# A change to a kernel

A Trainium2 kernel in Tile. Each change is traced through the code before it is run; then its result is given, and at the end why.

## The inputs

From the reference program:

~~~python
D_MODEL = 1024
BATCH = 1
SEQ = 1024
DEPTH = 2
GLA_HEADS = 4
GLA_DK = 64
GLA_DV = 128
GLA_GATE_RANK = 16
GLA_TAU = 16.0
GLA_CHUNK = 64
MLA_HEADS = 4
MLA_NOPE = 128
MLA_ROPE = 64
MLA_V = 128
MLA_Q_RANK = 256
MLA_KV_RANK = 128
ROPE_THETA = 10000.0
ATTN_BLOCK = 128
D_GLA = GLA_HEADS * GLA_DV
D_MLA = MLA_HEADS * MLA_V
D_MIX = D_GLA + D_MLA
D_FF = 4 * D_MODEL
N_MOD = 6
RMS_EPS = 1e-6
IN_SIZES = (GLA_HEADS * GLA_DK, GLA_HEADS * GLA_DK, D_GLA, D_GLA, GLA_GATE_RANK,
            MLA_Q_RANK, MLA_KV_RANK, MLA_ROPE)
D_IN = sum(IN_SIZES)
DEPTH_2 = 1
CHUNK = 64
EPS = 1e-6
D_MIX_2 = D_MODEL
HEAD_DIM = 64
A_WIDTH = 3 * D_MIX_2 // 8
A_HEADS = A_WIDTH // HEAD_DIM
A_BLOCK = 128
B_WIDTH = 3 * D_MIX_2 // 8
B_HEADS = B_WIDTH // HEAD_DIM
CONV_WIDTH = 4
LRU_C = 8.0
C_WIDTH = D_MIX_2 - A_WIDTH - B_WIDTH
C_GROUP_DIM = 16
C_GROUPS = C_WIDTH // C_GROUP_DIM
C_STATE = 64
OFF_A_U = 0
OFF_A_V = OFF_A_U + A_WIDTH
OFF_B_X = OFF_A_V + A_WIDTH
N_GROUPS = 4
TOP_K = 2
def setup_inputs(seed=0):
    out = dict(first_inputs(seed))
    for name, value in second_inputs(seed + 1).items():
        if name != "x":
            out[name + "_2"] = value
    return out
def setup_inputs(seed=0):
    import zlib
    import numpy as np
    out = dict(_drawn_inputs(seed))
    spreads = {}
    factors = {'gla_out_norm': 5.075,
     'q_a_norm': 8.0,
     'kv_a_norm': 7.131,
     'q_norm_nope': 8.0,
     'k_norm_nope': 8.0,
     'q_norm_rope': 8.0,
     'k_norm_rope': 8.0,
     'norm_mix_g_2': 4.18,
     'a_v_norm_g_2': 8.0,
     'a_spatial_b_2': 8.0,
     'b_conv_b_2': 4.822,
     'b_rg_b_2': 8.0,
     'b_ig_b_2': 8.0,
     'c_a_re_2': 8.0,
     'c_glu_b_2': 8.0,
     'mix_out_norm_g_2': 5.119,
     'norm_ffn_g_2': 4.619,
     'router_group_b_2': 7.712,
     'router_expert_b_2': 23.343,
     'final_norm_g_2': 8.302}
    for name, (base, spread) in spreads.items():
        noise = np.random.default_rng([zlib.crc32(name.encode()), seed]).standard_normal(out[name].shape)
        drawn = base * np.exp(spread * noise) if base else spread * noise
        out[name] = jnp.asarray(drawn.astype(out[name].dtype))
    for name, factor in factors.items():
        out[name] = (out[name] * factor).astype(out[name].dtype)
    return out
~~~

## The kernel

This version passes the check below. Parts that the changes do not touch are left out, as marked.

~~~python
import numpy as np
from contextlib import ExitStack
import concourse.bass as bass
import concourse.tile as tile
from concourse import mybir
F32 = mybir.dt.float32
F32R = mybir.dt.float32r
I32 = mybir.dt.int32
AF = mybir.ActivationFunctionType
OP = mybir.AluOpType
AX = mybir.AxisListType
PSUM = bass.MemoryType.PSUM
DRAM = bass.MemoryType.DRAM
D = 1024
S = 1024
HALF = 512
EPS = 1e-6
NT = 8
# ... lines 19 to 21 left out
def host_constants():
# ... lines 23 to 26 left out
    for m in GLA_LEVELS:
        up = np.arange(128)[np.arange(128) % (2 * m) >= m]
        same = (p[:, None] // (2 * m)) == (p[None, :] // (2 * m))
        lv.append((same & (p[:, None] % (2 * m) < m))[:, up])
# ... lines 31 to 43 left out
class Base:
    def __init__(self, nc, tc, ctx, I):
        self.nc, self.tc, self.ctx, self.I = nc, tc, ctx, I
        e = ctx.enter_context
        self.cp = e(tc.tile_pool(name="cp", bufs=1))
        self.sb = e(tc.tile_pool(name="sb", bufs=1))
        self.pp = e(tc.tile_pool(name="pp", bufs=1, space=PSUM))
        self.dr = e(tc.tile_pool(name="dr", bufs=1, space=DRAM))
        self.cnt = {"X": 8, "Y": 8, "Z": 8, "M": 8, "e": 1, "t2": 4, "tg": 7, "a2": 4, "rl": 3, "bt": 4, "wr": 2, "wh": 2, "wl": 2}
        self.pcnt = {"ps": 4, "pS": 3, "pO": 1}
        self.R = ("X", "Y", "Z", "M")
# ... lines 55 to 59 left out
    def pg(self, tag, shape=(128, 1024), dt=F32):
        return self.sb.tile(list(shape), dt, tag=tag, name=self.nm(tag), bufs=self.cnt[tag])
    def t2(self, tag="t2", shape=(128, 512), dt=F32):
        return self.pg(tag, shape, dt)
    def ps(self, tag="ps", shape=(128, 512), dt=F32):
        return self.pp.tile(list(shape), dt, tag=tag, name=self.nm(tag), bufs=self.pcnt[tag])
    def small(self, tag, shape, dt=F32, bufs=4):
        return self.sb.tile(list(shape), dt, tag=tag, name=self.nm(tag), bufs=bufs)
    def const(self, name, shape, dt=F32):
        return self.cp.tile(list(shape), dt, tag=name, name=name)
    def load_const(self, name, src, shape, dt=F32, eng=None):
        t = self.const(name, shape, dt)
        (eng or self.nc.scalar).dma_start(t, src)
        return t
    def mm(self, out, lhsT, rhs, start=True, stop=True):
        self.nc.tensor.matmul(out, lhsT, rhs, start=start, stop=stop)
    def mm3(self, out, terms):
        n = len(terms)
        for i, (wh, wl, xh, xl) in enumerate(terms):
            self.mm(out, wh, xh, start=(i == 0), stop=False)
            self.mm(out, wh, xl, start=False, stop=False)
            self.mm(out, wl, xh, start=False, stop=(i == n - 1))
# ... lines 82 to 87 left out
    def act(self, *a, **k):
        if self.tab is None:
# ... lines 90 to 94 left out
        self.tab_ins.append(r.ins)
        return r
    def split(self, src, hi, lo):
        self.nc.scalar.activation(hi, src, AF.Copy)
        self.nc.vector.tensor_sub(lo, src, hi)
    def wpage(self, pieces, a, b, eng=None):
        raw = self.pg("wr", (128, a, b))
        for sel, src in pieces:
            self.last_w = (eng or self.nc.sync).dma_start(sel(raw) if sel else raw, src)
        hi, lo = self.pg("wh", (128, a, b), F32R), self.pg("wl", (128, a, b), F32R)
        self.split(raw, hi, lo)
        return hi, lo
    def wcols(self, w, c0, n=128):
        k = w.shape[0] // 128
        return self.wpage([(None, w[:, c0:c0 + n].rearrange("(k p) c -> p k c", p=128))], k, n)
    def rinv(self, psum, n, out, u=None):
        nc = self.nc
        if u is not None:
            self.act(u, psum, AF.Ln, scale=1.0 / n, bias=self.eps)
            self.act(u, u, AF.Exp, scale=-0.5)
            nc.scalar.activation(out, u, AF.Square)
            nc.vector.scalar_tensor_tensor(out, psum, n * EPS, out, op0=OP.add, op1=OP.mult)
            nc.vector.tensor_scalar(out, out, -0.5 / n, 1.5, op0=OP.mult, op1=OP.add)
            nc.vector.tensor_mul(out, out, u)
            return
        self.act(out, psum, AF.Ln, scale=1.0 / n, bias=self.eps)
        self.act(out, out, AF.Exp, scale=-0.5)
    def setup_consts(self):
        nc = self.nc
        I = self.I
        self.ident = self.load_const("ident", I["k_ident"], (128, 128))
        self.ones = self.const("ones", (128, 128))
        nc.vector.memset(self.ones, 1.0)
        self.eps = self.const("eps", (128, 1))
        nc.vector.memset(self.eps, EPS)
        self.one = self.ones[:, 0:1]
    def sigmoid_(self, out, x):
        self.act(out, x, AF.Exp, scale=-1.0)
        self.act(out, out, AF.Ln, bias=self.one)
        self.act(out, out, AF.Exp, scale=-1.0)
class Block1(Base):
    def setup_block1(self):
        nc = self.nc
        self.hmask = self.const("hmask", (128, 2))
        self.hbias = self.const("hbias", (128, 2))
        for a in range(2):
            for r in range(2):
                rs = slice(64 * r, 64 * r + 64)
                nc.vector.memset(self.hmask[rs, a:a + 1], 1.0 if a == r else 0.0)
                nc.vector.memset(self.hbias[rs, a:a + 1], 0.0 if a == r else -1e4)
# ... lines 145 to 150 stand in the diff
        g = nc.gpsimd
        for l, d in enumerate(self.lc):
            t = self.const(f"cols{l}", (128, 10))
            c = 0
            for n, s, k in (("qa", "q_a_norm", 2), ("kva", "kv_a_norm", 1), ("qn", "q_norm_nope", 1), ("kn", "k_norm_nope", 1),
                            ("go", "gla_out_norm", 1), ("bg", "b_gate", 2)):
                d[n] = t[:, c:c + k]
                g.dma_start(d[n], I[s][l].rearrange("(k p) -> p k", p=128))
                c += k
            for n, s in (("qr", "q_norm_rope"), ("kr", "k_norm_rope")):
                d[n] = t[:, c:c + 1]
                for i in range(2):
                    g.dma_start(t[64 * i:64 * i + 64, c:c + 1], I[s][l].rearrange("(p k) -> p k", k=1))
                c += 1
        self.rot = self.load_const("rot", I["k_rot"], (128, 128), eng=g)
        self.dup = self.load_const("dup", I["k_dup"], (128, 128), eng=g)
        self.blk = self.load_const("blk", I["k_blk"], (128, 128), eng=g)
        lv = self.t2("tg", (128, 7, 64))
# ... lines 169 to 171 left out
        self.causal = self.load_const("causal", I["k_causal"], (128, 128), eng=g)
    def cond(self):
        nc, I = self.nc, self.I
# ... lines 175 to 178 left out
    def ada_bias(self, l):
        nc = self.nc
        br = self.t2("rl", (48, 128))
# ... lines 182 to 185 left out
    def ada_steps(self, l, js, tags=("wr",)):
        nc, I = self.nc, self.I
        mod = self.lc[l]["mod"]
        for j in js:
            p = self.ps("pO")
            for q in range(2):
                c0 = j * 1024 + q * 512
                acc = self.t2("rl")
                for k4 in range(4):
                    raw = self.pg(tags[k4 % len(tags)], (128, 2, 512))
                    nc.sync.dma_start(raw, I["w_ada"][l, k4 * 256:k4 * 256 + 256, c0:c0 + 512].rearrange("(k p) c -> p k c", p=128))
                    for i in range(2):
                        kt = 2 * k4 + i
                        c = self.cnd[:, kt:kt + 1]
                        if kt == 0:
                            nc.vector.tensor_scalar_mul(acc, raw[:, i, :], c)
                        else:
                            nc.vector.scalar_tensor_tensor(acc, raw[:, i, :], c, acc, op0=OP.mult, op1=OP.add)
# ... lines 204 to 207 left out
            nc.vector.scalar_tensor_tensor(m, p[:, 0:8], 1.0 if j in (1, 4) else 0.0, m, op0=OP.add, op1=OP.add)
    def modc(self, l, j, kt):
        return self.lc[l]["mod"][:, 8 * j + kt:8 * j + kt + 1]
    def load_x(self):
        nc, I = self.nc, self.I
        x = I["x"][0]
        self.x = [self.pg(self.R[0]) for _ in range(NT)]
        for hf in range(2):
            rows = []
            for i in range(4):
                r = self.pg(self.R[3])
                t = hf * 4 + i
                nc.scalar.dma_start(r, x[t * 128:t * 128 + 128, :])
                rows.append(r)
            for kt in range(NT):
                p = self.ps()
                for i in range(4):
                    nc.tensor.transpose(p[:, 128 * i:128 * i + 128], rows[i][:, kt * 128:kt * 128 + 128], self.ident)
                dst = self.x[kt][:, hf * HALF:hf * HALF + HALF]
                nc.scalar.activation(dst, p, AF.Copy)
                self.x_done(kt, hf, False, nc.gpsimd)
            self.norm_half(hf, *self.adaptive(0, 0))
        with self.tc.issue_after(self.last_lo.ins):
            for kt in range(NT):
                nc.gpsimd.dma_start(self.xd[kt], self.x[kt])
            for dst, src in zip((self.snd, self.csd), self.rope_sc):
                for i in range(2):
                    nc.gpsimd.dma_start(dst[:, HALF * i:HALF * i + HALF], src[i])
    def x_done(self, kt, hf, spill, eng=None):
        nc = self.nc
        x = self.x[kt][:, hf * HALF:hf * HALF + HALF]
        if spill:
            nc.gpsimd.dma_start(self.xd[kt][:, hf * HALF:hf * HALF + HALF], x)
        if kt == 0:
            self.sq = [self.t2("bt")]
            nc.scalar.activation(self.sq[0], x, AF.Square)
            return
        sq = self.t2()
        nc.scalar.activation(sq, x, AF.Square)
        if kt < NT - 1:
            (eng or nc.vector).tensor_add(self.sq[0], self.sq[0], sq)
        else:
            self.sq.append(sq)
    def norm_half(self, hf, s1, sh):
        nc = self.nc
        hs = slice(hf * HALF, hf * HALF + HALF)
        p = self.ps("pS")
        for i, t in enumerate(self.sq):
            self.mm(p, self.ones, t, start=(i == 0), stop=(i == 1))
        r = self.t2()
        self.rinv(p, D, r)
        if hf == 0:
            self.h = [None, None]
        self.h[hf] = []
        for kt in range(NT):
            pg = self.pg(self.R[1 + hf], dt=F32R)
            hi, lo = pg[:, 0:HALF], pg[:, HALF:]
            a = self.t2()
            nc.vector.scalar_tensor_tensor(a, self.x[kt][:, hs], s1(kt), r, op0=OP.mult, op1=OP.mult)
            if sh is None:
                nc.scalar.activation(hi, a, AF.Copy)
                (nc.gpsimd if kt % 2 else nc.vector).tensor_sub(lo, a, hi)
            elif kt % 2:
                nc.scalar.activation(a, a, AF.Identity, bias=sh(kt))
                nc.scalar.activation(hi, a, AF.Copy)
                self.last_lo = nc.gpsimd.tensor_sub(lo, a, hi)
            else:
                nc.scalar.activation(hi, a, AF.Identity, bias=sh(kt))
                nc.vector.scalar_tensor_tensor(lo, a, sh(kt), hi, op0=OP.add, op1=OP.subtract)
            self.h[hf].append((hi, lo))
    def adaptive(self, l, j):
        return lambda kt: self.modc(l, j + 1, kt), lambda kt: self.modc(l, j, kt)
    def rope_tables(self):
        nc, I = self.nc, self.I
        pi = self.pg("wl", dt=I32)
        nc.gpsimd.dma_start(pi, I["positions"].to_broadcast([128, 1024]))
        fr = self.load_const("freq", I["k_freq"], (128, 1), eng=nc.gpsimd)
        ang = self.pg("wl")
# ... lines 286 to 302 left out
        hs = [slice(0, HALF), slice(HALF, S)]
# ... lines 304 to 308 left out
        for i in range(2):
            last = nc.scalar.activation(cs[i], k[:, hs[i]], AF.Sin, scale=-1.0, bias=hp)
# ... lines 311 to 316 left out
    def proj(self, page, hf, p, m=128):
        wh, wl = page
        self.mm3(p, [(wh[:, kt, :m], wl[:, kt, :m], *self.h[hf][kt]) for kt in range(NT)])
# ... lines 320 to 327 left out
    def mixer(self, l, side=None):
        nc, I = self.nc, self.I
# ... lines 330 to 332 left out
        HS = [slice(0, HALF), slice(HALF, S)]
        def aside(n):
            if side is not None:
                for _ in range(n):
                    with self.tc.issue_after(self.last_w.ins):
                        next(side, None)
        wk = w.rearrange("(k p) c -> p k c", p=128)
        tga = [None, None]
        raw = [[None, None] for _ in range(3)]
        def low_units(hf):
# ... lines 343 to 349 left out
            for i, c0 in enumerate((1552, 1680, 1808)):
                page = self.wcols(w, c0)
# ... lines 352 to 360 left out
        def qk_units(T):
            for dst, c00, sc in ((gq, 0, 0.125), (gk, 256, 1.0)):
                page = self.wcols(w, c00 + 128 * T)
# ... lines 364 to 375 left out
        bt = [[None, None], [None, None]]
        def norms(hf):
            for srcs, dh, dl, gain, n in (((raw[0][hf], raw[1][hf]), mqh, mql, lc["qa"], 256),
                                          ((raw[2][hf],), [mkh], [mkl], lc["kva"], 128)):
                p = self.ps("pS")
                for i, t in enumerate(srcs):
                    sq = self.t2()
# ... lines 383 to 390 left out
        def decays(hf):
            wg = self.t2("rl", (128, 256))
            nc.gpsimd.dma_start(wg[64:80], I["w_gate_up"][l])
            for T in range(2):
                p = self.ps("pS")
# ... lines 396 to 404 left out
                for c in range(4):
                    cc = slice(128 * c, 128 * c + 128)
# ... lines 407 to 410 left out
        def pe_units():
            ppe = self.wpage([(lambda r, k=k: r[:, k, :].rearrange("p (h c) -> p h c", c=64), wq[:, k, :, 128:192]) for k in range(2)], 2, 256)
            for hf in range(2):
# ... lines 414 to 416 left out
                for i in range(2):
                    cc = slice(128 * i, 128 * i + 128)
# ... lines 419 to 435 left out
                    p = self.ps("pS")
# ... lines 437 to 444 left out
        for _ in low_units(0):
# ... lines 446 to 450 left out
        def gv_units(hf):
            accs = [self.ps() for _ in range(4)]
            for k2 in range(4):
                wh, wl = self.wpage([(None, w[k2 * 256:k2 * 256 + 256, 512:1024].rearrange("(k p) c -> p k c", p=128))], 2, 512)
                for i in range(4):
                    ts = slice(i * 128, i * 128 + 128)
                    for j in range(2):
                        kt = 2 * k2 + j
                        hi, lo = self.h[hf][kt]
# ... lines 460 to 472 left out
        def gla_in(hf, T):
            while ("qk", T) not in ready:
                yield
            hs = HS[hf]
# ... lines 477 to 482 left out
            for a in range(2):
                p = self.ps("pS")
                for c in range(4):
                    cc = slice(128 * c, 128 * c + 128)
# ... lines 487 to 490 left out
            for li, m in enumerate(GLA_LEVELS):
# ... lines 492 to 499 left out
                for a in range(2):
                    nc.scalar.activation(Rq[:, a, :].rearrange("p (n m) -> p n m", m=m), Pv[:, :, 1, :], AF.Exp, scale=1.0 / 16,
                                         bias=self.hbias[:, a:a + 1])
                nc.scalar.activation(Pv[:, :, 0, :], Pv[:, :, 0, :], AF.Exp, scale=1.0 / 16)
                eng = nc.gpsimd if li % 2 else nc.vector
# ... lines 505 to 507 left out
                p = self.ps("pS")
                for c in range(4):
                    self.mm(p[:, 128 * c:128 * c + 128].rearrange("p (a t) -> p a t", a=2), P[:, 128 * c:128 * c + 128], Rq[:, :, 64 * c:64 * c + 64])
                for a in range(2):
                    dst = att[a].rearrange("p (c n u m) -> p c n u m", c=4, u=2, m=m)[:, :, :, 1, :]
                    src = p.rearrange("p (c a n m) -> p c a n m", c=4, a=2, m=m)[:, :, a, :, :]
# ... lines 514 to 516 left out
        def gla_out(hf, T):
            while ("gv", hf) not in ready:
                yield
            hs = HS[hf]
# ... lines 521 to 531 left out
            pkd = self.ps("pS")
# ... lines 533 to 541 left out
            for cp in range(2):
                po = self.ps("pS" if cp else "pO")
                for c in (2 * cp, 2 * cp + 1):
                    t = hf * 4 + c
                    cc = slice(128 * c, 128 * c + 128)
# ... lines 547 to 552 left out
                        pst = self.ps("pS", (128, 128))
# ... lines 554 to 561 left out
                sq = self.t2("tg")
                nc.scalar.activation(sq, po, AF.Square)
                pss = self.ps("pS")
# ... lines 565 to 572 left out
        def go_units():
            for e in range(4):
                page = self.wcols(w, 1024 + 128 * e)
# ... lines 576 to 588 left out
        live = [True]
# ... lines 590 to 594 left out
        def gla_gate(head, hf):
            if hf == 0:
                mh[head], ml[head] = self.pg(X, dt=F32R), self.pg(X, dt=F32R)
            o, sg = self.t2("rl"), self.t2("rl")
            nc.gpsimd.dma_start(o, self.god[head][:, HS[hf]])
            nc.gpsimd.dma_start(sg, self.sgd[head][:, HS[hf]])
            nc.gpsimd.tensor_mul(o, o, sg)
            self.split(o, mh[head][:, HS[hf]], ml[head][:, HS[hf]])
        def mla_steps():
            pkv = self.wpage([(None, I["w_kv_up"][l].rearrange("p (a c) -> p a c", a=1))], 1, 1024)
            pqn = self.wpage([(lambda r, k=k: r[:, k, :].rearrange("p (h c) -> p h c", c=128), wq[:, k, :, 0:128]) for k in range(2)], 2, 512)
# ... lines 606 to 608 left out
            for t in range(8):
                ts = slice(128 * t, 128 * t + 128)
                p = self.ps()
                self.mm3(p, [(mkh[:, ts], mkl[:, ts], kvh[:, :, 128:256], kvl[:, :, 128:256])])
                nc.scalar.activation(mv[t // 2][:, (t % 2) * 512:(t % 2) * 512 + 512], p, AF.Copy)
# ... lines 614 to 618 left out
            def mla_up(head):
# ... lines 620 to 622 left out
                for hf in range(2):
                    for dst, gain, terms in (
                        (qn, lc["qn"], [(pqn[0][:, k, 128 * head:128 * head + 128], pqn[1][:, k, 128 * head:128 * head + 128],
                                         mqh[k][:, HS[hf]], mql[k][:, HS[hf]]) for k in range(2)]),
                        (kn, lc["kn"], [(kvh[:, head, 0:128], kvl[:, head, 0:128], mkh[:, HS[hf]], mkl[:, HS[hf]])])):
                        p = self.ps()
                        self.mm3(p, terms)
                        sq = self.t2()
                        nc.scalar.activation(sq, p, AF.Square)
                        pss = self.ps()
                        self.mm(pss, self.ones, sq)
                        r = self.t2()
                        self.rinv(pss, 128, r, sq)
                        nc.vector.scalar_tensor_tensor(dst[:, HS[hf]], p, gain, r, op0=OP.mult, op1=OP.mult)
# ... lines 637 to 640 left out
            def attn_a(head, qb):
                qn, kn = ups[head]
                hb = slice(64 * (head % 2), 64 * (head % 2) + 64)
                qp = qpe[head // 2]
                qs = slice(128 * qb, 128 * qb + 128)
# ... lines 646 to 649 left out
                for bi in range(nb):
                    n = min(512, nk - 512 * bi)
                    ks = slice(512 * bi, 512 * bi + n)
                    p = self.ps("ps" if live[0] else "pS")
# ... lines 654 to 658 left out
                    banks.append((p, n))
# ... lines 660 to 662 left out
                for bi, (p, n) in enumerate(banks):
                    pr = self.t2("t2" if live[0] else "tg")
                    nc.scalar.activation(pr[:, :n], p[:, :n], AF.Exp, scale=scale, bias=st[:, 2:3], accum_out=st[:, 3 + bi:4 + bi])
                    prs.append((pr, n))
# ... lines 667 to 670 left out
            def attn_b(head, qb, state_):
                prs, st = state_
                if qb % 4 == 0:
                    outs[head] = self.ps("pS" if live[0] else "pO"), self.t2("t2" if live[0] else "tg")
                out, on = outs[head]
                oc = slice(128 * (qb % 4), 128 * (qb % 4) + 128)
                for bi, (pr, n) in enumerate(prs):
# ... lines 678 to 683 left out
                    else:
                        nc.scalar.activation(pts[:, :n], pt[:, :n], AF.Copy)
# ... lines 686 to 688 left out
                nc.scalar.activation(on[:, oc], out[:, oc], AF.Copy, scale=st[:, 5:6])
                if qb % 4 == 3:
# ... lines 691 to 697 left out
                    self.split(pt, mh[i][:, HS[hf]], ml[i][:, HS[hf]])
# ... lines 699 to 701 left out
            for i, it in enumerate(items):
# ... lines 703 to 706 left out
                queue.append((*it, attn_a(*it)))
# ... lines 708 to 710 left out
                    gla_gate(*gates.pop(0))
                yield
            for q in queue:
                attn_b(*q)
            assert not live[0]
            for g in gates:
                gla_gate(*g)
        self.weave((chain(qk_units(1), gv_units(0), pe_units(), gv_units(1), go_units(), mla_steps()), NB_), (gla_steps(), NA), (ropes(), 1))
        aside(1000)
        self.x = [self.pg(H1) for _ in range(NT)]
        self.R = (H1, W, X, H0)
        mixed = [[(mh[k][:, HS[hf]], ml[k][:, HS[hf]]) for k in range(8)] for hf in range(2)]
        for hf in range(2):
            for ct in range(8):
                wh, wl = self.wcols(I["w_out"][l], 128 * ct)
                xo = self.t2("rl")
                nc.gpsimd.dma_start(xo, self.xd[ct][:, HS[hf]])
                p = self.ps()
# ... lines 729 to 788 stand in the diff
    c["k_e16"] = np.tile(np.eye(16, dtype=np.float32), (2, 1))
    return c
class Block2(Block1):
    def setup_block2(self):
        nc, I = self.nc, self.I
        g = nc.gpsimd
        d = self.c2 = {}
        col = lambda a, n: a.rearrange("(k p) -> p k", p=128)
        t = self.const("cols2", (128, 33))
        c = 0
        for n, s, k in (("nm", "norm_mix_g_2", 8), ("vg", "a_v_norm_g_2", 3), ("cb", "b_conv_b_2", 3),
                        ("rb", "b_rg_b_2", 3), ("ib", "b_ig_b_2", 3), ("lam", "b_lambda_2", 3),
                        ("mo", "mix_out_norm_g_2", 8), ("gb", "c_glu_b_2", 2)):
            d[n] = t[:, c:c + k]
            g.dma_start(d[n], I[s][0].rearrange("(k p) -> p k", p=128))
            c += k
        t = self.const("c2cw", (128, 3, 4))
        for k in range(4):
            g.dma_start(t[:, :, k], I["b_conv_w_2"][0, k].rearrange("(t p) -> p t", p=128))
        d["cw"] = t
        d["R"] = self.const("c2R", (128, 8))
        dd = self.s5d = {}
        for n in ("xr", "xi", "yr", "yi", "pc", "ps"):
            dd[n] = self.dr.tile([128, 8, 128], F32, tag="s5" + n, name="s5" + n)
        dd["k"] = self.dr.tile([16, 16, 240], F32, tag="s5k", name="s5k")
        dd["m"] = self.dr.tile([128, 16, 128], F32, tag="s5m", name="s5m")
    def norm2(self):
        return lambda kt: self.c2["nm"][:, kt:kt + 1], None
    def s5_prep(self):
        nc, I = self.nc, self.I
        V, G, ACT = nc.vector, nc.gpsimd, nc.scalar
        dq = nc.gpsimd
        W = self.t2("tg", (128, 64, 8))
# ... lines 822 to 826 left out
        are, aim, dt = new(), new(), new()
# ... lines 828 to 833 left out
        def exp_tanh(dst, src, scale, tmp, tmp2):
            self.act(tmp, src, AF.Tanh, scale=scale)
            V.tensor_scalar(tmp2, tmp, -1.0, 1.0, op0=OP.mult, op1=OP.add)
            V.reciprocal(tmp2, tmp2)
            V.scalar_tensor_tensor(dst, tmp, 1.0, tmp2, op0=OP.add, op1=OP.mult)
        exp_tanh(dt, dt, 1.0 / 16, u, v)
        for _ in range(3):
            V.tensor_mul(dt, dt, dt)
        al, be = new(), new()
        V.tensor_mul(al, are, dt)
        V.tensor_mul(be, aim, dt)
        En, T1, T2 = new(9), new(9), new(9)
        for n in range(9):
            V.tensor_scalar_mul(En[:, n, :], al, float(n))
        exp_tanh(En, En, 0.5, T1, T2)
        V.tensor_copy(self.c2["R"], En[:, 8, :])
# ... lines 850 to 853 left out
        for cst in self.two_pi:
            V.scalar_tensor_tensor(be, u, -cst, be, op0=OP.mult, op1=OP.add)
        pic = float(np.float32(3.1415925))
        V.tensor_scalar(be, be, -pic, pic, op0=OP.max, op1=OP.min)
        pr, pi = T1, T2
# ... lines 859 to 862 left out
        self.act(pr[:, 1, :], u, AF.Sin, scale=-1.0, bias=self.hp)
        def cmul_steps(dr, di, ar, ai, br, bi, tmp, eng):
            eng.tensor_mul(dr, ar, br)
            eng.tensor_mul(tmp, ai, bi)
            yield
            eng.tensor_sub(dr, dr, tmp)
            eng.tensor_mul(di, ar, bi)
            yield
            eng.tensor_mul(tmp, ai, br)
            eng.tensor_add(di, di, tmp)
# ... lines 873 to 885 left out
        lr, li = T1, T2
# ... lines 887 to 902 left out
        bb = self.t2("tg", (128, 2, 8, 16))
        braw = self.t2("tg", (128, 2, 8, 16))
        for i, s in enumerate(("c_b_re_2", "c_b_im_2")):
            for a in range(2):
                dq.dma_start(braw[64 * a:64 * a + 64, i], I[s][0].rearrange("(t a) p c -> a p t c", a=2)[a])
        tmp = self.t2("tg", (128, 8, 16))
# ... lines 909 to 911 left out
        ct = self.t2("tg", (128, 2, 8, 16))
        yield
        cv = self.t2("tg", (128, 2, 2, 128))
        for i, s in enumerate(("c_c_re_2", "c_c_im_2")):
# ... lines 916 to 920 left out
        for i in range(2):
            for th in range(2):
                nc.tensor.transpose(p[:, 256 * i + 128 * th:256 * i + 128 * th + 128], cv[:, i, th], self.ident)
            for a in range(2):
                rs = slice(64 * a, 64 * a + 64)
# ... lines 926 to 930 left out
        kps = [self.ps("pS", (32, 512)) for _ in range(2)]
# ... lines 932 to 936 left out
        for th in range(2):
            T0 = 4 * th
            full = (128, 4, 8, 16)
            xr, xi, t1 = self.t2("bt", full), self.t2("bt", full), self.t2("bt", full)
# ... lines 941 to 951 left out
            t1 = self.t2("bt", full)
# ... lines 953 to 974 left out
        for th in range(2):
            kt = self.t2("bt", (128, 4, 128))
# ... lines 977 to 989 left out
        for th in range(2):
            T0 = 4 * th
            c, s, t1 = (self.t2("bt", (128, 4, 128)) for _ in range(3))
            V.memset(c[:, :, 0:1], 1.0)
            V.memset(s[:, :, 0:1], 0.0)
            wr, wi = self.small("dec", (128, 4), bufs=8), self.small("dec", (128, 4), bufs=8)
# ... lines 996 to 998 left out
            while n < 128:
# ... lines 1000 to 1004 left out
                if n < 64:
                    w2r, w2i, w3 = (self.small("dec", (128, 4), bufs=8) for _ in range(3))
                    cmul(w2r, w2i, wr, wi, wr, wi, w3, V)
                    wr, wi = w2r, w2i
# ... lines 1009 to 1014 left out
    def s5_x(self, w):
        nc = self.nc
        xt = [self.pg(self.R[3], (128, 8, 8, 16)) for _ in range(2)]
        raw = [self.pg(self.R[3]) for _ in range(2)]
        for gi in range(2):
            page = self.wcols(w, 1536 + 128 * gi)
# ... lines 1021 to 1024 left out
        for gi in range(2):
            for q in range(2):
                p = self.ps("pS")
                for j in range(4):
                    src = raw[gi].rearrange("p (k s) -> p s k", s=8)[:, 4 * q + j, :]
                    nc.tensor.transpose(p[:, 128 * j:128 * j + 128], src, self.ident)
                for j in range(4):
                    src = p[:, 128 * j:128 * j + 128].rearrange("p (g c) -> p g c", c=16)
# ... lines 1033 to 1038 left out
    def s5(self, xt, th):
        nc, I = self.nc, self.I
        V, G, ACT = nc.vector, nc.gpsimd, nc.scalar
# ... lines 1042 to 1050 left out
            p = self.ps("pS")
# ... lines 1052 to 1058 left out
        ub = [self.ps("pS") for _ in range(2)]
# ... lines 1060 to 1065 left out
        vr, vi, t1, t2 = (self.t2("tg") for _ in range(4))
# ... lines 1067 to 1072 left out
        wr, wi = self.t2("tg"), self.t2("tg")
        for T in range(4):
            cc = slice(128 * T, 128 * T + 128)
            R = self.c2["R"][:, T0 + T:T0 + T + 1].to_broadcast([128, 128])
# ... lines 1077 to 1080 left out
        dr, di = sr[:, :, 1:128], si[:, :, 1:128]
        G.memset(sr[:, :, 0:1], 0.0)
        G.memset(si[:, :, 0:1], 0.0)
        t1, t2 = self.t2("tg"), self.t2("tg")
# ... lines 1085 to 1095 left out
            p = self.ps("pS")
# ... lines 1097 to 1104 left out
    def s5_gelu(self, ytm):
        nc = self.nc
        V, ACT = nc.vector, nc.scalar
# ... lines 1108 to 1110 left out
        for s4 in range(2):
            p = self.ps("pS")
            for j in range(4):
                src = ytm[:, 4 * s4 + j].rearrange("p t a c -> p (t a c)")
                nc.tensor.transpose(p[:, 128 * j:128 * j + 128], src, self.ident)
            dst = yt.rearrange("p (k s) -> p s k", s=8)[:, 4 * s4:4 * s4 + 4, :]
            src = p.rearrange("p (s k) -> p s k", k=128)
# ... lines 1118 to 1122 left out
    def s5_glu(self, yc):
        nc, I = self.nc, self.I
# ... lines 1125 to 1127 left out
        for hf in range(2):
            hs = slice(HALF * hf, HALF * hf + HALF)
            for j in range(2):
                p = self.ps("pS")
# ... lines 1132 to 1138 left out
    def lru_prep(self):
        nc = self.nc
        V, ACT = nc.vector, nc.scalar
        lam = self.c2["lam"]
        W = self.const("c2lw", (128, 4, 3))
        s, z, z2, p = (W[:, i, :] for i in range(4))
        V.tensor_scalar_mul(p, lam, -1.0)
        V.tensor_tensor(s, lam, p, op=OP.max)
# ... lines 1147 to 1157 left out
        V.scalar_tensor_tensor(p, p, 2.0, s, op0=OP.mult, op1=OP.add)
        V.tensor_scalar_mul(p, p, -8.0)
        self.c2["rate"] = p
    def mixer2_load(self):
        nc, I = self.nc, self.I
# ... lines 1163 to 1172 left out
        for q in range(2):
            raw = self.t2("tg", (128, 3, 128))
            g.dma_start(raw, I["a_spatial_w_2"][0, 3 * q:3 * q + 3].rearrange("h i j -> i h j"))
            p = self.ps("pS")
# ... lines 1177 to 1187 left out
    def lru_gates(self, bx, gt):
        nc = self.nc
        V, G, ACT = nc.vector, nc.gpsimd, nc.scalar
        d = self.c2
        out = []
        for j in range(3):
# ... lines 1194 to 1205 left out
            for hf, xc in enumerate(xcs):
                hs = slice(HALF * hf, HALF * hf + HALF)
                i = self.t2("tg")
                for x, (t, bias) in enumerate(((r[:, hs], "rb"), (i, "ib"))):
                    p = self.ps("pS")
# ... lines 1211 to 1216 left out
    def lru_scan(self, bx, rt):
        nc = self.nc
        V, G, ACT = nc.vector, nc.gpsimd, nc.scalar
        for j, (rp, thp) in enumerate(rt):
            prev = 0.0
            for hf in range(2):
                hs = slice(HALF * hf, HALF * hf + HALF)
                r, th, i = rp[:, hs], thp[:, hs], bx[j][:, hs]
                self.act(r, r, AF.Exp, scale=self.c2["rate"][:, j:j + 1])
                sq = self.t2()
# ... lines 1227 to 1235 left out
    def sgu_sum(self, vt, hf):
        ss = self.ps("pO")
        for j in range(3):
            sq = self.t2()
# ... lines 1240 to 1242 left out
    def sgu(self, vt, hf):
        nc = self.nc
        V, G, ACT = nc.vector, nc.gpsimd, nc.scalar
        hs = slice(HALF * hf, HALF * hf + HALF)
# ... lines 1247 to 1253 left out
            p = self.ps("pS")
# ... lines 1255 to 1264 left out
            p = self.ps("pS")
# ... lines 1266 to 1270 left out
    def group_norm(self, tiles, k0, hf):
        nc = self.nc
        hs = slice(HALF * hf, HALF * hf + HALF)
        ss = self.ps("pS")
        for j, t in enumerate(tiles):
            sq = self.t2()
# ... lines 1277 to 1285 left out
    def mixer2(self):
        nc, I = self.nc, self.I
        V, G, ACT = nc.vector, nc.gpsimd, nc.scalar
        A, B, C, W = self.R
        w = I["w_in_2"][0]
        HS = [slice(0, HALF), slice(HALF, S)]
        GELU, LNEXP = "gelu_apprx_tanh_and_others", "natural_log_exp_and_others"
        def proj3(dst, c0, act, fn, hfs=(0, 1)):
# ... lines 1294 to 1320 left out
        for hf in range(2):
# ... lines 1322 to 1325 left out
        for hf in range(2):
# ... lines 1327 to 1339 left out
        for hf in range(2):
# ... lines 1341 to 1366 left out
class Block3(Block2):
    def setup_block3(self):
        nc, I = self.nc, self.I
# ... lines 1370 to 1378 left out
        nc, I = self.nc, self.I
# ... lines 1380 to 1383 left out
        self.before = pack[:, 0:128]
# ... lines 1385 to 1394 left out
        wr = self.wrt = pack[:, 160:320].rearrange("p (k e) -> p k e", e=20)
# ... lines 1396 to 1412 left out
        nc, I = self.nc, self.I
        V, ACT = nc.vector, nc.scalar
        hs = slice(HALF * hf, HALF * hf + HALF)
        p = self.ps()
        for kt in range(8):
# ... lines 1418 to 1425 left out
                p = self.ps("pS")
# ... lines 1427 to 1442 left out
    def moe_route(self):
        nc, I = self.nc, self.I
        V, G, ACT = nc.vector, nc.gpsimd, nc.scalar
        A, B, C, W = self.R
        keep = ("ga0", "ga1")
# ... lines 1448 to 1465 left out
        w4 = self.rt_part(424, 4)
# ... lines 1467 to 1480 left out
        V.reduce_sum(gw, t4, axis=AX.X)
# ... lines 1482 to 1485 left out
        V.reduce_sum(es, es4, axis=AX.X)
        m1, m2 = sm("m1", (128, 8)), sm("m2", (128, 8))
# ... lines 1488 to 1507 left out
        p = self.ps("pS", (128, 256))
# ... lines 1509 to 1521 left out
        V.tensor_tensor(c1, other, mine, op=OP.is_equal)
        V.tensor_mul(c1, c1, self.rt_part(0, 256).rearrange("p (a b) -> p a b", b=16))
        V.tensor_tensor(c2, other, mine, op=OP.is_gt)
        V.tensor_add(c1, c1, c2)
        rank = sm("rank", (128, 16))
        V.reduce_sum(rank, c1, axis=AX.X)
# ... lines 1528 to 1532 left out
        V.reduce_sum(er, c2, axis=AX.X)
# ... lines 1534 to 1557 left out
        V.reduce_sum(er, c1, axis=AX.X)
# ... lines 1559 to 1565 left out
        V.tensor_tensor(sl, pos, bc(cap), op=OP.is_ge)
# ... lines 1567 to 1570 left out
        V.tensor_tensor(tokv, self.rt_part(416, 8), self.pid.to_broadcast([128, 8]), op=OP.add)
        self.slot = []
        pt = self.ps("pS", (128, NBLK))
# ... lines 1574 to 1598 left out
        V, ACT = nc.vector, nc.scalar
# ... lines 1600 to 1611 left out
        hi, lo = self.pg(self.R[2], (128, 8, 128), F32R), self.pg(self.R[2], (128, 8, 128), F32R)
# ... lines 1613 to 1622 left out
        raw = self.pg(self.R[1], (128, 2, 512))
        nc.sync.dma_start(raw, src.rearrange("o (k p) c -> p (o k) c", p=128))
        hi, lo = self.pg(self.R[0], (128, 2, 512), F32R), self.pg(self.R[0], (128, 2, 512), F32R)
# ... lines 1626 to 1628 left out
        nc, I = self.nc, self.I
        n = len(xs)
        g = [self.ps("pS") for _ in range(n)]
# ... lines 1632 to 1642 left out
        hs = []
# ... lines 1644 to 1660 left out
    def down(self, ev, ht, store):
        nc, I = self.nc, self.I
        for q in range(2):
            pages = [self.weight(I["expert_w_down_2"][0][bass.ds(ev, 1), 256 * k2:256 * k2 + 256, 512 * q:512 * q + 512]) for k2 in range(2)]
            for b, (hi, lo) in enumerate(ht):
                y = self.ps()
                for f in range(4):
                    wh, wl = pages[f // 2]
                    hf_, lf_ = hi[:, 128 * f:128 * f + 128], lo[:, 128 * f:128 * f + 128]
                    self.mm(y, hf_, wh[:, f % 2, :], start=(f == 0), stop=False)
                    self.mm(y, hf_, wl[:, f % 2, :], start=False, stop=False)
                    self.mm(y, lf_, wh[:, f % 2, :], start=False, stop=(f == 3))
                o = self.t2()
                if q:
                    nc.vector.tensor_copy(o, y)
                else:
                    nc.scalar.activation(o, y, AF.Copy)
                store(b, q, o)
    def moe_experts(self):
        nc, I = self.nc, self.I
# ... lines 1681 to 1712 left out
        nc, I = self.nc, self.I
        V, G, ACT = nc.vector, nc.gpsimd, nc.scalar
# ... lines 1715 to 1752 left out
        for _ in self.ada_steps(0, (0, 1), (self.R[1], self.R[2])):
# ... lines 1754 to 1780 left out
    I = {n: nc.dram_tensor(n, a.shape, mybir.dt.from_np(a.dtype), kind="ExternalInput").ap() for n, a in arrays.items()}
# ... lines 1782 to 1787 left out
~~~

## The check

Each version is built for the chip and then run in the instruction-level simulator with its race detector on. The run must end, and the outputs must be finite and agree with the reference within bounds. A version can fail by a data race, a semaphore race, a deadlock, NaN or inf, wrong values, a read of memory that it has not written, or a refusal by the build. The simulator fills memory that was never written with NaN and refuses most reads of bytes that still belong to an earlier tile. Tile gives a tile its slot at its first write; tiles of one tag take their slots in the order in which the code first writes them, while other ready work may be reordered; a deadlock over slots is found when the kernel is built.

## Change 1, to the kernel above

~~~diff
--- before.py
+++ after.py
@@ -145,6 +145,7 @@
         self.xd = [self.dr.tile([128, 1024], F32, tag=f"xd{i}", name=f"xd{i}") for i in range(NT)]
         self.sgd = [self.dr.tile([128, 1024], F32, tag=f"sgd{i}", name=f"sgd{i}") for i in range(4)]
         self.god = [self.dr.tile([128, 1024], F32, tag=f"god{i}", name=f"god{i}") for i in range(4)]
+        self.hd = [self.dr.tile([128, 1024], F32, tag=f"hd{i}", name=f"hd{i}") for i in range(32)]
         self.lc = [{"mod": self.const(f"mod{l}", (128, 48))} for l in range(2)]
     def load_block1(self):
         nc, I = self.nc, self.I
@@ -729,60 +730,166 @@
                 self.mm3(p, [(wh[:, k, :], wl[:, k, :], *mixed[hf][k]) for k in range(8)])
                 nc.vector.scalar_tensor_tensor(self.x[ct][:, HS[hf]], p, self.modc(l, 2, ct), xo, op0=OP.mult, op1=OP.add)
                 self.x_done(ct, hf, False)
-            self.norm_half(hf, *self.adaptive(l, 3))
+            self.norm_T(hf, *self.adaptive(l, 3))
+    def norm_T(self, hf, s1, sh):
+        nc = self.nc
+        V, G, ACT = nc.vector, nc.gpsimd, nc.scalar
+        hs = slice(hf * HALF, hf * HALF + HALF)
+        p = self.ps("pS")
+        for i, t in enumerate(self.sq):
+            self.mm(p, self.ones, t, start=(i == 0), stop=(i == 1))
+        r = self.t2()
+        self.rinv(p, D, r)
+        def normed(kt, tag):
+            a = self.t2(tag)
+            V.scalar_tensor_tensor(a, self.x[kt][:, hs], s1(kt), r, op0=OP.mult, op1=OP.mult)
+            ACT.activation(a, a, AF.Identity, bias=sh(kt))
+            return a
+        def put(op, src, page, eng):
+            if page:
+                pg = self.pg(page, dt=F32R)
+                hi, lo = pg[:, 0:HALF], pg[:, HALF:]
+            else:
+                n = 2 * len(self.B.get(op, ()))
+                hi, lo = (self.t2("tg" if n + i < 7 else "a2", dt=F32R) for i in range(2))
+            ACT.activation(hi, src, AF.Copy)
+            eng.tensor_sub(lo, src, hi)
+            self.B.setdefault(op, []).append((hi, lo))
+        if hf == 0:
+            self.B, self.f0 = {}, []
+            for kt in range(NT):
+                a = normed(kt, "tg" if kt < 7 else "a2")
+                self.f0.append(a)
+                put("B11" if kt < 4 else "B21", a, self.R[1], G if kt % 2 else V)
+            return
+        for j in range(4):
+            b11, b21 = self.f0[j], self.f0[4 + j]
+            b12, b22 = normed(j, "t2"), normed(4 + j, "a2")
+            t1 = self.t2("rl")
+            V.tensor_sub(t1, b12, b11)
+            G.tensor_sub(b12, b22, b12)
+            put("B22", b22, self.R[3], V)
+            V.tensor_sub(b22, b22, t1)
+            put("T2", b22, self.R[2], V)
+            put("T1", t1, self.R[2], V)
+            G.tensor_sub(b21, b21, b22)
+            put("T3", b12, self.R[3], G)
+            put("T4", b21, None, G)
     def mlp(self, l, following, side=None):
         nc, I = self.nc, self.I
-        A = self.R[3]
+        V, G, ACT = nc.vector, nc.gpsimd, nc.scalar
         HS = [slice(0, HALF), slice(HALF, S)]
         wu, wd = I["w_mlp_up"][l], I["w_mlp_down"][l]
-        NC = 16
-        acts = {}
+        B = self.B
         def aside(n):
             if side is not None:
                 for _ in range(n):
                     with self.tc.issue_after(self.last_w.ins):
                         next(side, None)
-        def up(c, hfs):
-            if c not in acts:
-                acts[c] = [self.pg(A, dt=F32R) for _ in range(4)]
-            ah, al = acts[c][:2], acts[c][2:]
-            for j in range(2):
-                page = self.wcols(wu, 256 * c + 128 * j)
-                for hf in hfs:
-                    p = self.ps()
-                    self.proj(page, hf, p)
-                    r = self.t2()
-                    nc.scalar.activation(r, p, AF.Relu)
-                    nc.scalar.activation(ah[j][:, HS[hf]], r, AF.Square)
-                    nc.gpsimd.tensor_mul(r, r, r)
-                    nc.vector.tensor_sub(al[j][:, HS[hf]], r, ah[j][:, HS[hf]])
-                aside(1)
-        def down(c, hfs, last=False):
-            ah, al = acts[c][:2], acts[c][2:]
-            for q in range(2):
-                wh, wl = self.wpage([(None, wd[256 * c:256 * c + 256, 512 * q:512 * q + 512].rearrange("(k p) c -> p k c", p=128))], 2, 512)
-                for hf in hfs:
-                    for i in range(4):
-                        ct = 4 * q + i
-                        cc = slice(128 * i, 128 * i + 128)
-                        p = self.ps()
-                        self.mm3(p, [(wh[:, j, cc], wl[:, j, cc], ah[j][:, HS[hf]], al[j][:, HS[hf]]) for j in range(2)])
-                        nc.vector.scalar_tensor_tensor(self.x[ct][:, HS[hf]], p, self.modc(l, 5, ct), self.x[ct][:, HS[hf]],
-                                                       op0=OP.mult, op1=OP.add)
-                        if last:
-                            self.x_done(ct, hf, True)
-                aside(1)
-        for hf in range(2):
-            for c in range(2):
-                up(c, (hf,))
-        for c in range(NC - 2):
-            down(c, (0, 1))
-            up(c + 2, (0, 1))
-        aside(1000)
-        for hf in range(2):
-            down(NC - 2, (hf,))
-            down(NC - 1, (hf,), True)
-            self.norm_half(hf, *following)
+        def page(srcs):
+            hi, lo = self.pg("wh", (128, 2, 4, 128), F32R), self.pg("wl", (128, 2, 4, 128), F32R)
+            for i, s in enumerate(srcs):
+                self.split(s, hi[:, i], lo[:, i])
+            return [(hi[:, i], lo[:, i]) for i in range(len(srcs))]
+        def prod(w, op, tag="ps"):
+            p = self.ps(tag)
+            for j in range(4):
+                bh, bl = B[op][j]
+                self.mm(p, w[0][:, j, :], bh, start=(j == 0), stop=False)
+                self.mm(p, w[0][:, j, :], bl, start=False, stop=False)
+                self.mm(p, w[1][:, j, :], bh, start=False, stop=(j == 3))
+            return p
+        def plus(p, t, tag=None):
+            o = self.t2(tag) if tag else t
+            V.tensor_add(o, p, t)
+            return o
+        def keep(p):
+            m = self.t2("bt")
+            ACT.activation(m, p, AF.Copy)
+            return m
+        def done(t, ff, hf, eng):
+            ACT.activation(t, t, AF.Relu)
+            if eng is ACT:
+                ACT.activation(t, t, AF.Square)
+            else:
+                eng.tensor_mul(t, t, t)
+            nc.sync.dma_start(self.hd[ff][:, HS[hf]], t)
+        NPRE = 4
+        m1s, pgs = {}, {}
+        for u in range(NPRE + 1):
+            if u < NPRE:
+                raw = self.pg("wr", (128, 8, 128))
+                self.last_w = nc.sync.dma_start(raw, wu[:, 256 * u:256 * u + 128].rearrange("(k p) c -> p k c", p=128))
+                hi, lo = self.pg("wh", (128, 8, 128), F32R), self.pg("wl", (128, 8, 128), F32R)
+                self.split(raw, hi, lo)
+                pgs[u] = [(hi[:, 4 * i:4 * i + 4, :], lo[:, 4 * i:4 * i + 4, :]) for i in range(2)]
+                m1s[u] = keep(prod(pgs[u][0], "B11"))
+            if u:
+                done(plus(prod(pgs[u - 1][1], "B21", "pS"), m1s[u - 1], "rl"), 2 * u - 2, 0, ACT)
+        raws = 0
+        for u in range(16):
+            K = []
+            for k in range(2):
+                raw = self.pg(("wr", "wr", "e")[raws % 3], (128, 4, 256))
+                raws += 1
+                self.last_w = nc.sync.dma_start(raw, wu[512 * k:512 * k + 512, 256 * u:256 * u + 256].rearrange("(k p) c -> p k c", p=128))
+                K.append(raw)
+            a11, a21 = K[0][:, :, 0:128], K[0][:, :, 128:256]
+            a12, a22 = K[1][:, :, 0:128], K[1][:, :, 128:256]
+            s1, s2, s4 = (self.t2("a2", (128, 4, 128)) for _ in range(3))
+            G.tensor_add(s1, a21, a22)
+            G.tensor_sub(s2, s1, a11)
+            G.tensor_sub(a21, a11, a21)
+            G.tensor_sub(s4, a12, s2)
+            if u < NPRE:
+                w2, w1 = page((s2, s1))
+                m1 = m1s[u]
+                c12 = plus(prod(w2, "T2"), m1, "t2")
+                p5 = prod(w1, "T1", "pS")
+            else:
+                w11, w2 = page((a11, s2))
+                m1 = keep(prod(w11, "B11"))
+                c12 = plus(prod(w2, "T2"), m1, "t2")
+                w1, w12 = page((s1, a12))
+                p5 = prod(w1, "T1", "pS")
+                done(plus(prod(w12, "B21"), m1), 2 * u, 0, ACT)
+            w3, w4 = page((a21, s4))
+            c21 = plus(prod(w3, "T3"), c12, "t2")
+            plus(p5, c12)
+            c22 = plus(p5, c21, "rl")
+            done(c22, 2 * u + 1, 1, G)
+            plus(prod(w4, "B22", "pS"), c12)
+            done(c12, 2 * u, 1, G)
+            w22, = page((a22,))
+            plus(prod(w22, "T4"), c21)
+            done(c21, 2 * u + 1, 0, G)
+        for g in range(8):
+            A = self.R[1] if g % 2 == 0 else self.R[3]
+            acts = []
+            for i in range(4):
+                raw = self.pg(self.R[2])
+                nc.sync.dma_start(raw, self.hd[4 * g + i])
+                hi, lo = self.pg(A, dt=F32R), self.pg(A, dt=F32R)
+                self.split(raw, hi, lo)
+                acts.append((hi, lo))
+            for hfs in (((0, 1),) if g < 7 else ((0,), (1,))):
+                for q in range(4):
+                    wh, wl = self.wpage([(None, wd[512 * g:512 * g + 512, 256 * q:256 * q + 256].rearrange("(k p) c -> p k c", p=128))], 4, 256)
+                    for ct in (2 * q, 2 * q + 1):
+                        cc = slice(128 * (ct % 2), 128 * (ct % 2) + 128)
+                        for hf in hfs:
+                            p = self.ps()
+                            self.mm3(p, [(wh[:, k, cc], wl[:, k, cc], acts[k][0][:, HS[hf]], acts[k][1][:, HS[hf]]) for k in range(4)])
+                            V.scalar_tensor_tensor(self.x[ct][:, HS[hf]], p, self.modc(l, 5, ct), self.x[ct][:, HS[hf]],
+                                                   op0=OP.mult, op1=OP.add)
+                            if g == 7:
+                                self.x_done(ct, hf, True)
+                    if g < 7:
+                        aside(3 if g else 2)
+                if g == 7:
+                    self.norm_half(hfs[0], *following)
+            if g == 6:
+                aside(1000)
 def host_constants2():
     c = {}
     p = np.arange(128)
~~~

### Trace

1. Hunks in order.
   - `setup_block1` adds 32 DRAM tiles `hd{i}`, [128,1024] fp32.
   - The mixer's tail calls `norm_T` in place of `norm_half`.
   - `norm_T` is new. It fills `self.B` in pages of R[1], R[2], R[3] and in tags "tg" and "a2", with scratch in "t2", "rl" and "a2".
   - `mlp` is rewritten. The up projection is a seven-product block multiply using wr/e raw, wh/wl, a2, bt, t2, rl and PSUM ps/pS. Its results go to `hd`, and the down projection reads them back in eight groups. The side work moves into the down phase.

2. Is the algebra right? The output block row is ff 2u or 2u+1, the inner halves are kt 0-3 and 4-7, and the columns are hf 0 and 1.
   - Code: s1=a21+a22, s2=s1-a11, a21:=a11-a21, s4=a12-s2.
   - Activations: t1=b12-b11; `G.tensor_sub(b12, b22, b12)` gives T3=b22-b12; b22 is stored as B22 and then becomes T2=b22-t1; `G.tensor_sub(b21, b21, b22)` gives b21-T2, the negative of the usual T4.
   - Outputs: c12=M1+s2·T2=U2; c21=U2+S3·T3=U3; `plus(p5, c12)` gives U2+M5; c22=U3+M5. Then c12+=s4·B22, and c21+=a22·(b21-T2).
   - Expanding c21: the classic form is U3-a22·(T2-b21), so adding with the flipped sign agrees. C11=a11·b11+a12·b21 comes from M1 plus the B21 product. All four blocks match.

3. Does the in-place order hurt? S3 overwrites a21 after s1 has read it, and nothing later wants the old a21. T3 overwrites b12 after t1 has read it. `put("B22", b22...)` is written before b22 becomes T2. Tile orders write-after-read on the same tile, so these hold.

4. Pages. R=(H1,W,X,H0), and x holds eight in R[0].
   - On hf 0 only R[1] is filled: four B11 and four B21, eight of eight. The old `norm_half(0)` also took R[1] at this point, so that tag is free while `mixed` is still needed.
   - On hf 1, after the last w_out matmul, R[3] gets four B22 and four T3, and R[2] gets four T2 and four T1. The old code filled these same tags at or after this point. Each count is eight, so no page waits on a sibling.

5. Could "tg" deadlock? It has seven slots. On hf 0, f0[0..6] take all seven and f0[7] goes to a2. T4 needs seven more tg tiles and one a2.
   - j=0: hi can take f0[0]'s slot, dead after t1. lo needs another, because f0[4] is its own source. f0[1] is freed by j=1's `V.tensor_sub(t1, b12, b11)`. That instruction needs only t2, a2 and rl tiles and no T4 tile, so it may run first.
   - j=1: hi takes f0[4], lo takes f0[2] after j=2's t1. j=2: hi takes f0[5], lo takes f0[3] after j=3's t1. j=3: n=6, so hi takes f0[6] and lo (n+1=7) goes to a2.
   - The reverse dependency would be j=1..3's t1 needing a T4 result. None does, so the chain ends.

6. Could a2, with four slots, block step 5? f0[7] is held to the end, and b22 for j=0..2 takes the other three. b22 for j=3 needs one back: b22 of j=0 dies after put T2 and the b21 subtraction, neither of which waits for a tg slot. T4's last lo then takes a slot from b22 of j=1 or 2. A fixed rotation would instead have sent j=3's b22 to f0[7]'s slot, which is released only after it. Slots come from a pool of free ones, so this does not arise. For t2, r plus three b12 fill four; b12 of j=0 is released by T3's put into R[3]. rl has three for t1, released by T2 and put T1.

7. The up loop's a2: T4's lo keeps one slot, and s1, s2, s4 take the other three. Next u's s1 waits for the first of this u's s1, s2 and s4 to be freed, each last read by `page`. No cycle, though no spare.

8. wr/wh/wl/bt. Raw tags go wr,wr | e,wr | wr,e | wr,wr..., so two raws per u always fit in two wr plus one e. The pages of u=0 are (s2,s1), (S3,s4), (a22); at u=4 there are four pages through two slots, each consumed before the slot after next needs it. The a22 page writes only index 0 and `page` returns only that, so no unwritten half is read. bt: NPRE=4 fills four; u=0 reads m1s[0] into c12 and the preloop has already read it for C11, so by u=4 a slot is free. Earlier users of tag e stand in lines left out; the tag is one page, as requested here.

9. PSUM. p5 holds one pS across c12 and c22, while `prod(w4, "B22", "pS")` takes a second of three. Each product is twelve matmuls into its own bank, start at j=0 and stop at j=3. Each output is 512 fp32, exactly one 2 KiB bank. V reads only one PSUM input per add, which the Trainium skill's PSUM page permits. G computes only on SBUF tiles, such as raws, s tiles, c tiles and split parts.

10. The DRAM trip. `nc.sync.dma_start(self.hd[ff][:, HS[hf]], t)` writes and `nc.sync.dma_start(raw, self.hd[4 * g + i])` reads, both on SP. The Trainium skill's DMA page says that two DMAs on one queue are not ordered, so a semaphore is needed. `hd` are pool tiles, so Tile tracks the pair and puts in that wait. Coverage: C11 writes (2u,0), c12 (2u,1), c21 (2u+1,0), c22 (2u+1,1), u=0..15: all 64 halves are written. Layer 1's rewrite follows layer 0's reads by the same tracking.

11. Down. Row 512g+128k matches hd[4g+k]; the wd page is (128,4,256) and cc stays within 256. acts use R[1] on even g and R[3] on odd, eight pages each, free after u=15's products. raw uses R[2]. At g=7 acts sit in R[3], so `norm_half` takes R[1] and R[2] once those groups are done. With a single hf, ct runs 0..7, so `x_done` sets `sq` at 0 and appends at 7.

12. Side work. If it includes the tg-heavy preparation, T4 holds all seven tg slots through the up phase. Every `aside` now stands in the down loop, after T4's last reader in code order. `aside(1000)` at g=6 exhausts it before `following` reads modulation columns.

13. Accuracy. The sums add a few roundings of fp32 size, and each operand keeps its hi/lo split with three products. The error grows by a small factor; the later router could amplify it only near a tie.

14. Forecast: no fault found. The riskiest access is T4's reuse of f0's tg slots; `V.tensor_sub(t1, b12, b11)`, which frees them without needing any T4 tile, closes it. Remaining doubt is in the unseen users of "e", and in numerical growth.

Verdict before the run: it passes the check (chance of passing: 82 in 100).

### Result

The version passed the check.

## Why change 1 passed

A near version deadlocked:

~~~text
DeadlockException: Deadlock detected!
Tile e_1145_5442 (needed by I-5443, InstDMACopy from kernel.py::832) is waiting for a slot of tag 'e' of pool 'sb' (bufs=1); all of that tag's slots are held by e_1127_5333.
Tile bt_1119_5269 (needed by I-5270, InstActivation from kernel.py::802) is waiting for a slot of tag 'bt' of pool 'sb' (bufs=4); all of that tag's slots are held by bt_1090_5097, bt_1095_5118, bt_1101_5155, bt_1107_5192.
Tile wr_1161_5547 (needed by I-5548, InstDMACopy from kernel.py::832) is waiting for a slot of tag 'wr' of pool 'sb' (bufs=2); all of that tag's slots are held by wr_1128_5335, wr_1144_5440.
[cut]
~~~

From that version to this one:

~~~diff
--- before.py
+++ after.py
@@ -792,23 +792,29 @@
                 self.split(s, hi[:, i], lo[:, i])
             return [(hi[:, i], lo[:, i]) for i in range(len(srcs))]
-        def prod(p, w, op, start, stop=True):
+        def prod(w, op, tag="ps"):
+            p = self.ps(tag)
             for j in range(4):
                 bh, bl = B[op][j]
-                self.mm(p, w[0][:, j, :], bh, start=(start and j == 0), stop=False)
+                self.mm(p, w[0][:, j, :], bh, start=(j == 0), stop=False)
                 self.mm(p, w[0][:, j, :], bl, start=False, stop=False)
-                self.mm(p, w[1][:, j, :], bh, start=False, stop=(stop and j == 3))
+                self.mm(p, w[1][:, j, :], bh, start=False, stop=(j == 3))
+            return p
+        def plus(p, t, tag=None):
+            o = self.t2(tag) if tag else t
+            V.tensor_add(o, p, t)
+            return o
         def keep(p):
             m = self.t2("bt")
             ACT.activation(m, p, AF.Copy)
             return m
-        def done(t, ff, hf):
+        def done(t, ff, hf, eng):
+            ACT.activation(t, t, AF.Relu)
+            if eng is ACT:
+                ACT.activation(t, t, AF.Square)
+            else:
+                eng.tensor_mul(t, t, t)
             nc.sync.dma_start(self.hd[ff][:, HS[hf]], t)
-        def c11(p, u):
-            t = self.t2("rl")
-            ACT.activation(t, p, AF.Relu)
-            ACT.activation(t, t, AF.Square)
-            done(t, 2 * u, 0)
         NPRE = 4
-        m1s, ps_, pgs = {}, {}, {}
+        m1s, pgs = {}, {}
         for u in range(NPRE + 1):
             if u < NPRE:
@@ -818,10 +824,7 @@
                 self.split(raw, hi, lo)
                 pgs[u] = [(hi[:, 4 * i:4 * i + 4, :], lo[:, 4 * i:4 * i + 4, :]) for i in range(2)]
-                ps_[u] = self.ps()
-                prod(ps_[u], pgs[u][0], "B11", True)
-                m1s[u] = keep(ps_[u])
+                m1s[u] = keep(prod(pgs[u][0], "B11"))
             if u:
-                prod(ps_[u - 1], pgs[u - 1][1], "B21", False)
-                c11(ps_[u - 1], u - 1)
+                done(plus(prod(pgs[u - 1][1], "B21", "pS"), m1s[u - 1], "rl"), 2 * u - 2, 0, ACT)
         raws = 0
         for u in range(16):
@@ -839,43 +842,26 @@
             G.tensor_sub(a21, a11, a21)
             G.tensor_sub(s4, a12, s2)
-            q, r = self.ps("pS"), self.ps()
             if u < NPRE:
                 w2, w1 = page((s2, s1))
                 m1 = m1s[u]
-                prod(q, w2, "T2", True)
-                prod(r, w1, "T1", True)
+                c12 = plus(prod(w2, "T2"), m1, "t2")
+                p5 = prod(w1, "T1", "pS")
             else:
-                p = self.ps()
                 w11, w2 = page((a11, s2))
-                prod(p, w11, "B11", True)
-                m1 = keep(p)
-                prod(q, w2, "T2", True)
+                m1 = keep(prod(w11, "B11"))
+                c12 = plus(prod(w2, "T2"), m1, "t2")
                 w1, w12 = page((s1, a12))
-                prod(r, w1, "T1", True)
-            m5 = keep(r)
-            c12 = self.t2()
-            V.tensor_add(c12, q, m1)
-            if u >= NPRE:
-                prod(p, w12, "B21", False)
-                c11(p, u)
+                p5 = prod(w1, "T1", "pS")
+                done(plus(prod(w12, "B21"), m1), 2 * u, 0, ACT)
             w3, w4 = page((a21, s4))
-            prod(q, w3, "T3", False)
-            prod(r, w4, "B22", False)
-            c22 = self.t2()
-            V.tensor_add(c22, q, m5)
-            V.tensor_add(c12, c12, r)
-            V.scalar_tensor_tensor(c12, c12, 0.0, c12, op0=OP.max, op1=OP.mult)
-            done(c12, 2 * u, 1)
+            c21 = plus(prod(w3, "T3"), c12, "t2")
+            plus(p5, c12)
+            c22 = plus(p5, c21, "rl")
+            done(c22, 2 * u + 1, 1, G)
+            plus(prod(w4, "B22", "pS"), c12)
+            done(c12, 2 * u, 1, G)
             w22, = page((a22,))
-            prod(q, w22, "T4", False)
-            G.tensor_add(c22, c22, m1)
-            ACT.activation(c22, c22, AF.Relu)
-            G.tensor_mul(c22, c22, c22)
-            done(c22, 2 * u + 1, 1)
-            c21 = self.t2("rl")
-            V.tensor_add(c21, q, m1)
-            ACT.activation(c21, c21, AF.Relu)
-            G.tensor_mul(c21, c21, c21)
-            done(c21, 2 * u + 1, 0)
+            plus(prod(w22, "T4"), c21)
+            done(c21, 2 * u + 1, 0, G)
         for g in range(8):
             A = self.R[1] if g % 2 == 0 else self.R[3]
~~~

The easiest place to break was tag `bt`, `"bt": 4`. The preloop's `m1s[u] = keep(prod(pgs[u][0], "B11"))` takes all four slots and keeps them for the main loop.

For u=0..3 this version asks for no fifth tile. `p5 = prod(w1, "T1", "pS")` stays in PSUM and is added straight from there by `plus(p5, c12)` and `plus(p5, c21, "rl")`. The last reader of `m1s[0]` is `c12 = plus(prod(w2, "T2"), m1, "t2")`, and C11 has read it already. So a slot is free before `m1 = keep(prod(w11, "B11"))` at u=4.

The near version had `m5 = keep(r)` at u=0, a fifth `bt`. Its `m1` was read last by `V.tensor_add(c21, q, m1)`. That line follows `prod(q, w22, "T4", False)`, which accumulates into the `q` that `V.tensor_add(c22, q, m5)` must first read. So `m5` waited for a slot that only `m5` could free.

The message shows it: bt_1119_5269, at an activation, waits while four `bt` tiles hold every slot. That these are `m1s[0]` to `m1s[3]` is likely, from the order of the names. The `e` and `wr` waits are raws of later trips, likely blocked behind it.

The deciding rule, a slot frees only after its tile's last reader, comes from code and message. That build gave no program.

On a chip. No chip run of this version is shown, and a pass in the simulator leaves that open.

The trace in hindsight. The forecast was right. Step 8 decided it: "NPRE=4 fills four; u=0 reads m1s[0] into c12", freeing a slot by u=4. It did not say that keeping `p5` in PSUM is what spares a fifth `bt`; step 9 records that `p5` holds one of three `pS`. Recounts agree: seven tg slots and one a2 for T4, raw tags `wr,wr | e,wr | wr,e | wr,wr`, four pages from u=4.

Step 6 rested on slots coming from a free pool, and steps 8 and 12 on unseen users of `e` and unseen side work. The pass settles those for this build, and step 13's numerical growth for this check's inputs only.

To carry over. When a prologue fills every slot of a tag with values kept for a later loop, check whether that loop requests the same tag before the last reader of the first kept value, and whether that reader depends on the request.
